# Transformer trunk with convolution module, sparse attention and gated feed-forward layers

A Trainium2 kernel in Tile, and a series of changes to it. Each change is traced through the code, then its result is given.

The kernel streams weights through rotating SBUF slots, splits them into high and low parts, and projects the gain-scaled activations on TensorE into PSUM, with the norm factor applied to the result. In `conv_module` the eight gated chunks go to three kinds of 31-tap depthwise convolution: chunks 0 and 2 on VectorE (`conv_dve`), chunks 1 and 3 on ScalarE and GpSimd (`conv_pool`, with `conv_share` taking the last taps of chunk 3), and chunks 4 to 7 as banded matmuls (`conv_pe`) whose layout is swapped through DRAM. `CONV_AT` lists the steps traced after each chunk, among them the shift, the `conv_pe` and `conv_share` convolutions, and the layer-norm steps `ln_stat`, `ln_sum`, `ln_tok` and `ph_sum`. The scheduler derives semaphores from tile accesses and gives each tag `bufs` slots. Calls of `after` add ordering edges on top, such as the one that puts every summing matmul behind `last["conv"]`.

## The inputs

The reference program's inputs, by name, type and shape:

~~~text
x: float32 [1, 512, 1024]
positions: int32 [512]
norm_mix: float32 [2, 1024]
norm_ffn: float32 [2, 1024]
ffn_w_in: float32 [2, 1024, 5632]
ffn_w_out: float32 [2, 2816, 1024]
conv_w_in: float32 [1, 1024, 2048]
conv_b_in: float32 [1, 2048]
conv_w_dw: float32 [1, 31, 1024]
conv_b_dw: float32 [1, 1024]
conv_ln_g: float32 [1, 1024]
conv_ln_b: float32 [1, 1024]
conv_w_out: float32 [1, 1024, 1024]
nsa_w_in: float32 [1, 1024, 2608]
nsa_q_gain: float32 [1, 64]
nsa_k_gain: float32 [1, 3, 64]
nsa_cmp_pos: float32 [1, 2, 32, 64]
nsa_cmp_w1: float32 [1, 2, 2048, 64]
nsa_cmp_b1: float32 [1, 2, 64]
nsa_cmp_w2: float32 [1, 2, 64, 64]
nsa_w_out: float32 [1, 1024, 1024]
s5_lam_re: float32 [0, 64, 64]
s5_lam_im: float32 [0, 64, 64]
s5_log_step: float32 [0, 64]
s5_b_re: float32 [0, 64, 64, 16]
s5_b_im: float32 [0, 64, 64, 16]
s5_c_re: float32 [0, 64, 16, 64]
s5_c_im: float32 [0, 64, 16, 64]
s5_d: float32 [0, 1024]
s5_w_glu: float32 [0, 1024, 2048]
s5_b_glu: float32 [0, 2048]
pool_w: float32 [0, 4, 256, 256]
pool_scale: float32 [0, 1024]
~~~

## The kernel

This version passes the check below. Parts that the changes do not touch are left out, as marked.

~~~python
import math
from contextlib import ExitStack
import numpy as np
import concourse.bass as bass
import concourse.tile as tile
from concourse import mybir
from concourse._compat import with_exitstack
F32 = mybir.dt.float32
F32R = mybir.dt.float32r
BF16 = mybir.dt.bfloat16
I32 = mybir.dt.int32
AF = mybir.ActivationFunctionType
ALU = mybir.AluOpType
AX = mybir.AxisListType
PSUM = bass.MemoryType.PSUM
P = 128
T = 512
D = 1024
NK = 8
FF = 2816
NF = 22
DH = 64
TAPS = 31
NCMP = 31
NEG = -1e30
RMS_EPS = 1e-6
LN_EPS = 1e-5
SCALE = DH ** -0.5
NGRP = 4
REP = 4
V_NM0, V_NF0, V_NM1, V_NF1 = 0, 8, 16, 24
V_BA, V_BG, V_BDW, V_LNG, V_LNB = 32, 40, 48, 56, 64
V_QG, V_QGP, V_KG, V_KGP = 72, 73, 74, 77
V_CB = 80
V_INVF, V_SGN, V_ISR, V_NISR = 82, 83, 84, 85
NVEC = 86
C_ID = 0
C_CADD = 128
C_CMUL = C_CADD + 256
NCST = C_CMUL + 128
N_MASK = 0
N_VM = 128
N_SEL = N_VM + 256
N_ST = N_SEL + 64
N_E = N_ST + 12
NNSA = N_E + 768
DVE_CONV = (0, 2)
POOL_CONV = (1, 3)
PE_CONV = (4, 5, 6, 7)
LN_ORDER = (0, 1, 2, 3)
WARM = 6
WARM0 = 10
MAN = {}
TAB_K = 0
PRELOAD = True
SUM_V = (0, 3)
NSA_HOOKS = ("", "", "a", "b", "", "", "", "lc")
LOADQ = "sync"
FIN7 = 7
FINA = True
UF_BUFS = 3
BAND_BUFS = 3
BAND_V = (3,)
QV_ORDER = (0, 1, 2, 3, 4, 5, 6, 7, 8, 9)
MIDS = {4: ("k2",), 5: ("k3",), 6: ("k4",), 7: ("k5",)}
POSTS = {4: ("qy0", "m"), 5: ("o",), 7: ("n0",)}
VHOOKS = ((("qy1", "n1"), ("n2", "n3"), ("p", "p0", "p1")), (("p2",), (), ()))
LATE = ("p3",)
LATE_AT = (0, 1, 2)
TAIL = ((), (), ())
BAND_OFF = -100000
CONV_AT = {5: ("s",), 6: ("c4",), 7: ("g0", "n0"),
           8: ("d3", "w", "n1", "c5", "m0", "m1", "c6", "g1", "n2", "n3", "c7", "m2", "m3", "t", "g2", "g3")}
AR_B = 1
NB_V = ()
DVE_SEQ = True
nln = len(LN_ORDER)
PH_B = 48
NPH = PH_B + 32
LN_PER = 1
FLIP_V = (1,)
SQB = 5
PMB = 4
Q2B = 3
STB = 3
SCB = 1
WARMS = {3: 3, 6: 9, 7: 4, "t": 2, "m": 7, "r": 9}
EVAC_V = ((), (1, 3))
W_AT = (6, 12)
FFN_H = (5, 7)
STK_P = (0,)
OUT_N = 256
OHA = 4
OLAG = 0
SPLIT = {7: 2}
SHARE = {3: 6}
EH = 2
T1B = 1
QA_TAG = "qsq"
VW = (304, 256)
# ... lines 101 to 111 left out
def trunk(ctx: ExitStack, tc: tile.TileContext, A, out):
    nc = tc.nc
    cst = ctx.enter_context(tc.tile_pool(name="cst", bufs=1))
    xp = ctx.enter_context(tc.tile_pool(name="xp", bufs=1))
    wp = ctx.enter_context(tc.tile_pool(name="wp", bufs=3))
    tp = ctx.enter_context(tc.tile_pool(name="tp", bufs=2))
    hx = [ExitStack()]
    hps = [hx[0].enter_context(tc.tile_pool(name="hp", bufs=1, reuse_waits="tile"))]
    cnt = [0]
    def nm(s):
        cnt[0] += 1
        return f"{s}_{cnt[0]}"
    units = []
    def add(name, i, cols):
        units.append((A[name][i], cols))
# ... lines 127 to 134 left out
    def add_ffn(l):
        for i in range(4):
            add("fw_s", l * 4 + i, 1024)
        for i in range(40):
            add("fw_in", l * 40 + i, 1024)
        for m in range(8):
            for i in range(2):
                add("fw_o8", l * 16 + m * 2 + i, 1024)
            add("fw_o6", l * 8 + m, 768)
# ... lines 144 to 161 left out
    def after(a, b):
        if b is not None:
            tc.add_manual_dep(a.ins, b.ins.name, mybir.DependencyInfo(
                mybir.DependencyClass.NoSync, mybir.DependencyReason.DATA), reason="order")
        return a
    state = {"next": 0}
    def w_dma(i):
        if i in raws or i >= len(units):
            return
        ap, cols = units[i]
        t = wp.tile([P, 1024], F32, tag="wr", name=f"wr{i}")
        nc.sync.dma_start(t[:, :cols], ap)
        raws[i] = t
    def w_hi(i):
        if i in split or i >= len(units):
            return
        w_dma(i)
        cols = units[i][1]
        hi = wp.tile([P, 1024], F32R, tag="wh", name=f"wh{i}", bufs=2)
        lo = wp.tile([P, 1024], F32R, tag="wl", name=f"wl{i}", bufs=2)
        after(nc.scalar.activation(hi[:, :cols], raws[i][:, :cols], AF.Copy), pin.get(AF))
        split[i] = (hi, lo)
    def w_lo(i=None):
        i = state["next"] if i is None else i
        if i in los or i >= len(units):
            return
        cols = units[i][1]
        hi, lo = split[i]
        after(nc.vector.tensor_tensor(lo[:, :cols], raws[i][:, :cols], hi[:, :cols], ALU.subtract), pin.get(ALU))
        los.add(i)
    def next_w(ahead=True):
        i = state["next"]
        w_hi(i)
        w_lo(i)
        state["next"] += 1
        if ahead:
            w_hi(i + 1)
        for k in range(i, i + 4):
            w_dma(k)
        return split[i]
    zb = cst.tile([P, T], BF16, name="zb")
    nc.vector.memset(zb, 0.0)
    if PRELOAD:
        dummy = cst.tile([P, 1], F32, name="dummy")
        nc.scalar.activation(dummy, zb[:, :1], AF.Copy)
    vec = cst.tile([P, NVEC], F32, name="vec")
    nc.sync.dma_start(vec, A["vec"])
    x = [xp.tile([P, T], F32, tag=f"x{m}", name=f"x{m}") for m in range(NK)]
# ... lines 210 to 215 left out
    cb = cx0.enter_context(tc.tile_pool(name="cb", bufs=1, side="right"))
    wtab = cb.tile([P, npe, 320], F32, name="wtab")
    i16 = cb.tile([P, 16], F32, name="i16")
    ph = cb.tile([P, NPH], F32, name="ph")
    wdw = cb.tile([P, NK * TAPS], F32, name="wdw")
    cc = cst.tile([P, NCST], F32, name="cc")
    def load_tables():
        for t, n in ((i16, "i16"), (cc, "cc"), (wtab, "wtab"), (wdw, "wdw"), (ph, "ph")):
            nc.sync.dma_start(t, A[n])
    ident = cc[:, C_ID:C_ID + 128]
    def v(col, n=1):
        return vec[:, col:col + n]
    ones1 = cst.tile([P, 1], F32, name="ones1")
    nc.gpsimd.memset(ones1, 1.0 / D)
    onesb = cst.tile([P, P], F32, name="onesb")
    nc.gpsimd.memset(onesb, 1.0 / D)
    halfpi = cst.tile([P, 1], F32, name="halfpi")
    nc.gpsimd.memset(halfpi, math.pi / 2)
    def mm3(ps, wh, wl, xh, xl, first, last):
        nc.tensor.matmul(ps, wh, xh, start=first, stop=False)
        nc.tensor.matmul(ps, wh, xl, start=False, stop=False)
        nc.tensor.matmul(ps, wl, xh, start=False, stop=last)
    def rsqrt(pool, a, rows, n, tag, eng=None):
        y = pool.tile([rows, n], F32, tag=tag + "y", name=nm("rsy"), bufs=1)
        t = pool.tile([rows, n], F32, tag=tag + "t", name=nm("rst"), bufs=1)
# ... lines 241 to 253 left out
    def warm(ps, n, behind=None):
        for _ in range(n):
            after(nc.tensor.matmul(ps, zb[:, :P], zb, start=True, stop=True), behind)
    hh, hl = [None] * NK, [None] * NK
    def split_x(m, gcol):
        hh[m] = hps[0].tile([P, T], F32R, tag=f"hh{m}", name=nm(f"hh{m}"))
        hl[m] = hps[0].tile([P, T], F32R, tag=f"hl{m}", name=nm(f"hl{m}"))
        g = v(gcol + m)
        nc.scalar.activation(hh[m], x[m], AF.Copy, scale=g)
        nc.vector.scalar_tensor_tensor(hl[m], x[m], g, hh[m], ALU.mult, ALU.subtract)
    def sum_x(m, acc, eng=None, on_v=False):
        sq = acc if m == 0 else tp.tile([P, T], F32, tag="sq", name=nm("sq"))
        if on_v:
            nc.vector.tensor_tensor(sq, x[m], x[m], ALU.mult)
        else:
            nc.scalar.activation(sq, x[m], AF.Square)
        if m > 0:
            (eng or nc.gpsimd).tensor_tensor(acc, acc, sq, ALU.add)
    def finish_x(m, gcol, acc, eng=None):
        split_x(m, gcol)
        sum_x(m, acc, eng)
    def fin(m):
        return nc.vector if m >= FIN7 else nc.gpsimd
    def new_acc():
        return tp.tile([P, T], F32, tag="acc", name=nm("acc"), bufs=1)
    def norm_a(acc, pool, tag):
        ps = pool.tile([P, T], F32, tag=tag, name=nm("ssq"))
        for t in range(4):
            nc.tensor.matmul(ps[:, t:t + 1], acc[:, t * P:(t + 1) * P], ones1, start=True, stop=True)
        a = tp.tile([P, 4], F32, tag="ra", name=nm("ra"))
        nc.vector.tensor_scalar(a, ps[:, :4], RMS_EPS, None, ALU.add)
        return rsqrt(tp, a, P, 4, "rs4")
    def norm_b(r, pool, tag):
        ps2 = pool.tile([P, T], F32, tag=tag, name=nm("rbc"))
        for t in range(4):
            nc.tensor.matmul(ps2[:, t * P:(t + 1) * P], r[:, t:t + 1].to_broadcast([P, P]), ident,
                             start=True, stop=True)
        R = tp.tile([P, T], F32, tag="Rb", name=nm("Rb"), bufs=1)
        nc.scalar.activation(R, ps2, AF.Copy)
        return R
    def proj_start(pool, tag, xh, xl, hooks=None, pre=None):
        hooks = hooks or {}
        pss = [pool.tile([P, T], F32, tag=tag, name=nm("pp")) for _ in range(4)]
# ... lines 297 to 312 left out
    def proj_tile(pool, tag, xh=None, xl=None, mid=None):
        xh, xl = xh or hh, xl or hl
        ps = pool.tile([P, T], F32, tag=tag, name=nm("pp"))
# ... lines 316 to 324 left out
    def conv_module():
        acc = new_acc()
        with ExitStack() as cx:
            cp = cx.enter_context(tc.tile_pool(name="cp", bufs=1, side="right"))
            ct = cx.enter_context(tc.tile_pool(name="ct", bufs=2, side="right"))
            pa = cx.enter_context(tc.tile_pool(name="pa", bufs=1, space=PSUM))
            px = ExitStack()
            pm = px.enter_context(tc.tile_pool(name="pm", bufs=4, space=PSUM))
            pc = px.enter_context(tc.tile_pool(name="pc", bufs=2, space=PSUM))
            warm(pc.tile([P, T], F32, tag="pc", name="warm"), WARM0)
            u = [cp.tile([P, 32 + T], F32, tag=f"u{i}", name=f"u{i}") for i in range(NK)]
# ... lines 336 to 340 left out
            def make_band(j, eng, late=False):
                t = cp.tile([P, 320, 16], F32, tag="bd", bufs=BAND_BUFS, name=f"bd{j}")
                b_ = eng.tensor_tensor(t, i16[:, None, :].to_broadcast([P, 320, 16]),
                                       wtab[:, j, :].unsqueeze(2).to_broadcast([P, 320, 16]), ALU.mult)
                if late:
                    tc.keep_in_program_order(b_)
                band[j] = t
            pend = [pm.tile([P, T], F32, tag="pm", name=nm("pp")) for _ in range(2)]
# ... lines 349 to 364 left out
            R = norm_b(norm_a(acc, pa, "pa"), pa, "pa")
            last = {}
            def glu(i, pA, pG):
                gr = ct.tile([P, T], F32, tag="A", bufs=3, name=f"gr{i}")
                nc.vector.tensor_tensor(gr, pG, R, ALU.mult)
                last["glu_act"] = nc.scalar.activation(gr, gr, AF.Sigmoid, bias=v(V_BG + i))
                ar = ct.tile([P, T], F32, tag="B", bufs=AR_B, name=f"ar{i}")
                nc.vector.tensor_tensor(ar, pA, R, ALU.mult)
# ... lines 373 to 375 left out
                else:
                    dst = u[i][:, 32:]
                last["glu"] = nc.vector.scalar_tensor_tensor(dst, ar, v(V_BA + i), gr, ALU.add, ALU.mult)
            def wtap(i, j):
                return wdw[:, i * TAPS + j:i * TAPS + j + 1]
            def conv_dve(i):
                c = pc.tile([P, T], F32, tag="pc", name=f"cv{i}")
                z = nc.vector.tensor_scalar(c, u[i][:, 2:2 + T], wtap(i, 0), v(V_BDW + i), ALU.mult, ALU.add)
                if DVE_SEQ:
                    after(z, last.get("dve"))
                for j in range(1, TAPS):
                    dst = vch[i] if j == TAPS - 1 else c
                    last["dve"] = nc.vector.scalar_tensor_tensor(dst, u[i][:, 2 + j:2 + j + T], wtap(i, j), c,
                                                                 ALU.mult, ALU.add)
                vt[i] = vch[i]
            def conv_share(i):
                c = sh["part", i] = pc.tile([P, T], F32, tag="pc", name=f"cs{i}")
                for j in range(TAPS - SHARE[i], TAPS):
                    first = j == TAPS - SHARE[i]
                    z = nc.vector.scalar_tensor_tensor(c, u[i][:, 2 + j:2 + j + T], wtap(i, j), sh["s"] if first else c,
                                                       ALU.mult, ALU.subtract if first else ALU.add)
                    if first:
                        after(z, last["dve"])
            def conv_pool(i):
                c = cp.tile([P, T], F32, tag=f"cq{i}", name=f"cq{i}")
                nc.gpsimd.tensor_scalar(c, u[i][:, 2:2 + T], wtap(i, 0), v(V_BDW + i), ALU.mult, ALU.add)
                for j in range(1, TAPS - SHARE.get(i, 0)):
                    t = ct.tile([P, T], F32, tag="ptap", bufs=3, name=nm("ptap"))
                    nc.scalar.activation(t, u[i][:, 2 + j:2 + j + T], AF.Copy, scale=wtap(i, j))
                    nc.gpsimd.tensor_tensor(c, c, t, ALU.add)
                vt[i] = c
            def views():
                z = tc.dram_tile([8, P, 64], F32, name=nm("swap"))
                return z.rearrange("r p t -> p r t"), z.rearrange("r (c g) t -> (r c) g t", g=8)
            def conv_pe_load(i):
                f = cp.tile([P, 8, 68], F32, tag="uf", bufs=UF_BUFS, name=f"uf{i}")
                nc.gpsimd.memset(f[:, :, :4], 0.0)
                chan, phase = views()
                nc.sync.dma_start(chan, u[i][:, 32:].rearrange("p (r t) -> p r t", r=8))
                nc.sync.dma_start(f[:, :, 4:], phase)
                return f
            def conv_pe(j, i, f):
                ce = f[:, :, 4:]
                chan, phase = views()
                nb = cp.tile([P, 8, 64], F32, tag="c", bufs=2, name=f"nb{i}")
                (nc.vector if i in NB_V else nc.gpsimd).tensor_tensor(
                    nb, ph[:, PH_B + 8 * j:PH_B + 8 * j + 8].unsqueeze(2).to_broadcast([P, 8, 64]),
                    sh["sp"][:, None, :].to_broadcast([P, 8, 64]), ALU.subtract)
                n = SPLIT.get(i, 8)
                for g0 in range(0, 8, n):
                    ps = pm.tile([P, n, 64], F32, tag="pm", name=f"cpe{i}")
                    for g in range(n):
                        for s in range(5):
                            for e in range(EH):
                                m = 8 // EH
                                b = (5 * (g0 + g) + s) * 8 + m * e
                                w = band[j][:, b:b + m, :].rearrange("p a b -> p (a b)")
                                last["conv"] = nc.tensor.matmul(
                                    ps[e * 64:e * 64 + 16 * m, g, :], w, f[:, g0 + g, 4 - s:68 - s],
                                    start=s == 0, stop=s == 4)
                    gs = slice(g0, g0 + n)
                    nc.vector.tensor_tensor(ce[:, gs], ps, nb[:, gs], ALU.add)
                    nc.sync.dma_start(phase[:, gs], ce[:, gs])
                    nc.scalar.activation(nb[:, gs], ce[:, gs], AF.Square)
                if j + BAND_BUFS < npe:
# ... lines 441 to 443 left out
                sh["g", i] = ce, nb, n
            sh = {}
            def by_phase(z):
                return z.rearrange("p (t r) -> p r t", r=8)
            def ln_shift(i):
                ps = pa.tile([P, T], F32, tag="pa", name="shift")
                nc.tensor.matmul(ps, onesb, vt[i], start=True, stop=True)
                s = ct.tile([P, T], F32, tag="s", name="s", bufs=1)
                nc.scalar.activation(s, ps, AF.Copy, scale=float(D / 128))
                s2 = cp.tile([P, 8, 64], F32, tag="c", bufs=2, name="s2")[:16]
                nc.scalar.activation(s2, by_phase(ps[:16]), AF.Copy, scale=float(D / 128))
                z = tc.dram_tile([8, 16, 64], F32, name=nm("swap"))
                nc.sync.dma_start(z.rearrange("r c t -> c r t"), s2)
                sp = cp.tile([P, 64], F32, name="sp")
                nc.sync.dma_start(sp, z.rearrange("r c t -> (r c) t"))
                sh["s"], sh["sp"] = s, sp
            def ln_stat(i):
                if i in SHARE:
                    z = nc.vector.tensor_tensor(vch[i], vt[i], sh["part", i], ALU.add)
                else:
                    z = nc.vector.tensor_tensor(vch[i], vt[i], sh["s"], ALU.subtract)
                after(z, last["glu"])
                q = ct.tile([P, T], F32, tag="A", name=f"lsq{i}", bufs=3)
                z = nc.scalar.activation(q, vch[i], AF.Square)
                after(z, last["glu_act"])
                return q
            def ln_sum(n, q):
                if n == 0:
                    sh["ps"] = pa.tile([P, T], F32, tag="pst", name="lnst", bufs=1)
                for e, z in enumerate((vch[LN_ORDER[n]], q)):
                    r0 = 64 * (n % 2) + 32 * e
                    z = nc.tensor.matmul(sh["ps"][r0:r0 + 32], onesb[:, :32], z, start=n < 2, stop=n >= nln - 2)
                    last["pe"] = after(z, last["conv"])
            def ph_sum(j):
                if j == 0:
                    sh["G"] = pm.tile([P, 8, 64], F32, tag="pm", name="lng")
                ce, q, n = sh["g", PE_CONV[j]]
                for g0 in range(0, 8, n):
                    gs = slice(g0, g0 + n)
                    for e, z in enumerate((ce, q)):
                        r0 = 64 * (j % 2) + 32 * e
                        z = nc.tensor.matmul(sh["G"][r0:r0 + 32, gs], ph[:, :32], z[:, gs], start=j < 2,
                                             stop=j >= npe - 2 and g0 + n == 8)
                        last["pe"] = after(z, last["conv"])
            def ln_tok():
                rows = ct.tile([P, 8, 64], F32, tag="ptap", name="rows", bufs=3)
                nc.scalar.activation(rows, by_phase(sh["ps"]), AF.Copy)
                ps = pm.tile([P, 4, 2, 2, 32], F32, tag="pm", name="lnrt")
                for b in range(4):
                    w = nc.tensor.transpose(ps[:, b].rearrange("p a b c -> p (a b c)"),
                                            rows[:, 2 * b:2 * b + 2].rearrange("p a t -> p (a t)"), ident)
                last["pe"] = w
                st = sh["st"] = ct.tile([P, 2, 4], F32, name="st4", bufs=1)
                nc.vector.tensor_reduce(st, ps[:, :, :, :, 0].rearrange("p t h e -> p e t h"), AX.X, ALU.add)
            def ln_rows():
                red = ct.tile([P, 64], F32, name="red", bufs=1)
                nc.vector.tensor_reduce(red, sh["G"].rearrange("p g t -> p t g"), AX.X, ALU.add)
                ps = pa.tile([P, 8], F32, tag="pst", name="lnpt", bufs=1)
                for o in range(2):
                    w = nc.tensor.matmul(ps[64 * o:64 * o + 64], red, ph[:, 32 + 8 * o:40 + 8 * o], start=True, stop=True)
                warm(sh["w"], WARMS["t"], w)
                st = sh["st"]
                nc.vector.tensor_tensor(st, st, ps.rearrange("p (e b) -> p e b", e=2), ALU.add)
                mean, msq = st[:, 0], st[:, 1]
                var = ct.tile([P, 4], F32, name="var4", bufs=1)
                nc.vector.scalar_tensor_tensor(var, mean, -1.0, mean, ALU.mult, ALU.mult)
                nc.vector.tensor_tensor(var, var, msq, ALU.add)
                nc.vector.tensor_scalar(var, var, 0.0, LN_EPS, ALU.max, ALU.add)
                rs = rsqrt(ct, var, P, 4, "lnr")
                for z in (mean, rs):
                    pb = (pm if z is mean else pa).tile([P, T], F32, tag="pm" if z is mean else "pa", name=nm("lnb"))
                    for b in range(4):
                        w = nc.tensor.matmul(by_phase(pb)[:, 2 * b:2 * b + 2], z[:, b:b + 1].to_broadcast([P, P]),
                                             ident.rearrange("p (a t) -> p a t", a=2), start=True, stop=True)
                    warm(sh["w"], WARMS["m" if z is mean else "r"], w)
                    if z is mean:
                        mb = ct.tile([P, T], F32, tag="s", name="mb", bufs=1)
                        nc.scalar.activation(mb, pb, AF.Copy)
                        for i in range(NK):
                            if i in PE_CONV:
                                vch[i] = cp.tile([P, T], F32, tag="c", bufs=2, name=f"c{i}")
# ... lines 525 to 529 left out
            def after_glu(i):
                if i in PE_CONV:
                    ups[i] = conv_pe_load(i)
                else:
                    with tc.high_priority(offset=-100000):
                        (conv_dve if i in DVE_CONV else conv_pool)(i)
            def at(i):
                for z in CONV_AT.get(i, ()):
# ... lines 538 to 541 left out
                    elif z == "w":
                        sh["w"] = pc.tile([P, T], F32, tag="pc", name="warm")
                    elif z[0] == "w":
                        warm(sh["w"], int(z[1:]), last["pe"])
                    elif z[0] == "d":
                        conv_share(int(z[1:]))
                    elif z[0] == "n":
                        sh[z] = ln_stat(LN_ORDER[int(z[1:])])
                    elif z[0] == "m":
                        ln_sum(int(z[1:]), sh["n" + z[1:]])
                    elif z[0] == "g":
                        ph_sum(int(z[1:]))
# ... lines 554 to 568 left out
            po = cx.enter_context(tc.tile_pool(name="po", bufs=6, space=PSUM, reuse_waits="tile"))
            ah, al = [], []
            def ln_out(i):
                nc.vector.tensor_tensor(vch[i], vch[i], rs, ALU.mult)
                y = ct.tile([P, T], F32, tag="A", bufs=3, name=f"lny{i}")
                if i == 0:
                    box["a"] = [cp.tile([P, NK, T], F32R, tag="bd", bufs=BAND_BUFS, name=f"a{s}") for s in range(2)]
# ... lines 576 to 589 left out
    def ffn(acc, gnext):
        with ExitStack() as cx:
            fp = cx.enter_context(tc.tile_pool(name="fp", bufs=1, side="right", reuse_waits="tile"))
            ft = cx.enter_context(tc.tile_pool(name="ft", bufs=2, side="right", reuse_waits="tile"))
            pm = cx.enter_context(tc.tile_pool(name="fpm", bufs=6, space=PSUM, reuse_waits="tile"))
            pa = cx.enter_context(tc.tile_pool(name="fpa", bufs=2, space=PSUM, reuse_waits="tile"))
            box = {}
            def norm_1():
                box["r"] = norm_a(acc, pa, "pa")
            def norm_2():
                box["R"] = norm_b(box["r"], pa, "pa")
            pss = proj_start(pm, "pm", hh, hl, {FFN_H[0]: norm_1, FFN_H[1]: norm_2})
            R = box["R"]
            ah, al = [], []
            def act(f, pG, pU):
                g = ft.tile([P, T], F32, tag="g", name=nm("g"))
                nc.vector.tensor_tensor(g, pG, R, ALU.mult)
                nc.scalar.activation(g, g, AF.Silu)
                y = ft.tile([P, T], F32, tag="y", name=nm("y"))
                nc.vector.tensor_tensor(y, pU, R, ALU.mult)
                nc.vector.tensor_tensor(y, y, g, ALU.mult)
                h_ = fp.tile([P, T], F32R, tag=f"ah{f}", name=nm("ah"))
                l_ = fp.tile([P, T], F32R, tag=f"al{f}", name=nm("al"))
# ... lines 613 to 623 left out
            for m in range(NK):
                ps = pm.tile([P, T], F32, tag="pm", name=nm("fo"))
# ... lines 626 to 640 left out
    def rope_tables():
        cosT = cst.tile([P, T], F32, name="cosT")
        sinT = cst.tile([P, T], F32, name="sinT")
        pos = tp.tile([P, T], I32, tag="sq", name="pos")
        nc.gpsimd.dma_start(pos, A["positions"].partition_broadcast(P))
        pf = tp.tile([P, T], F32, tag="sq", name="posf")
        n = tp.tile([P, T], F32, tag="sq", name="ropen")
# ... lines 648 to 663 left out
    def nsa(acc, cosT, sinT, gnext):
        cx = ExitStack()
        def pool(cxx, name, bufs, **kw):
            return cxx.enter_context(tc.tile_pool(name=name, bufs=bufs, **kw))
        ap_ = pool(cx, "ap", 1, side="right", reuse_waits="tile")
        mask = ap_.tile([P, T], F32, name="mask")
# ... lines 670 to 672 left out
        def consts(p):
            z = qk.tile([P, T], F32, tag="q2", name="cn", bufs=Q2B)
            nc.sync.dma_start(z[:, :256], A["cn"][:, N_VM:N_VM + 256])
            ez = [qk.tile([64, T], F32, tag=t, name=nm("cne"), bufs=b) for t, b in (("q2", Q2B), ("sc", 1))]
            for i in range(2):
                nc.sync.dma_start(ez[i][:, :384], A["cn"][:64, N_E + 384 * i:N_E + 384 * i + 384])
            sel = p.tile([P, 76], F32, name="sel")
            nc.sync.dma_start(sel, A["cn"][:, N_SEL:N_E])
            nc.sync.dma_start(mask[:, 384:], A["cn"][:, N_MASK:N_MASK + 128])
            er = p.tile([64, 6, P], F32R, name="er")
            def split_c():
                for i in range(2):
                    nc.scalar.activation(er[:, 3 * i:3 * i + 3], ez[i][:, :384].rearrange("p (a b) -> p a b", a=3), AF.Copy)
            rots = []
            for i in range(2):
                r_ = p.tile([P, T], F32, name=nm("rot"))
# ... lines 689 to 691 left out
        def qk_rs(C, ps, n, scale=1.0):
            p = C["p"]
            a = p.tile([P, T], F32, tag=QA_TAG, name=nm("qa"), bufs=SQB if QA_TAG == "qsq" else 1)
            nc.scalar.activation(a, ps, AF.Copy)
            pt = p2.tile([P, 4, n], F32, tag="p2", name=nm("qat"))
            for t in range(4):
                nc.tensor.matmul(pt[:, t, :], a[:, t * P:(t + 1) * P], C["sel"][:, 64:64 + n], start=True, stop=True)
            b = p.tile([P, 4 * n], F32, tag="qb", name=nm("qb"))
            nc.vector.tensor_scalar(b, pt.rearrange("p t n -> p (t n)"), RMS_EPS, None, ALU.add)
            y = rsqrt(p, b, P, 4 * n, "qr")
            y2 = p.tile([P, 4, 2, 32], F32, tag="qy2", name=nm("qy2"))
# ... lines 703 to 705 left out
            py = p2.tile([P, T], F32, tag="p2", name=nm("qyt"))
            for t in range(4):
                nc.tensor.transpose(py[:64, t * P:(t + 1) * P], y2[:, t].rearrange("p a n -> p (a n)"), ident)
            ys = p.tile([64, T], F32R, tag="qys", name=nm("qys"), bufs=2)
# ... lines 710 to 712 left out
        def qk_norm(C, q, c, y, dst, pp, tag):
            bc = pp.tile([P, T], F32, tag=tag, name=nm("bc"))
            after(nc.tensor.matmul(bc, C["er"][:, c, :], y, start=True, stop=True), pin.get("pe"))
            if dst is None:
                nc.vector.tensor_tensor(q, q, bc, ALU.mult)
            else:
                d, s = dst
                nc.vector.tensor_tensor(d, s(q), s(bc), ALU.mult)
# ... lines 721 to 729 left out
        def load_w1(c):
            t = ap_.tile([P, 2, 8, DH], F32, tag="w1v", name=f"w1_{c}", bufs=2)
            getattr(nc, LOADQ).dma_start(t, A["cw1"][c])
            w1[c] = t
        kr = [qk.tile([P, 16, 2, 32], F32, tag="S", name=f"kr{c}", bufs=STB) for c in range(2)]
        kb = {}
        C = consts(kp)
        w2 = kp.tile([P, 2, DH], F32, name="w2")
        def loads():
            for c in (1, 0):
                load_w1(c)
                for par in range(2):
                    nc.gpsimd.dma_start(w2[par * 64:par * 64 + 64, c], A["cw2"][c])
        ks, oT = [], []
        box = {}
        def norm_1():
            box["r"] = norm_a(acc, p2, "p2")
        def norm_2():
            box["R"] = norm_b(box["r"], p2, "p2")
        def nsa_hooks():
            f = {"l": loads, "c": C["split"], "a": norm_1, "b": norm_2}
            hs = {}
            for i, z in enumerate(NSA_HOOKS):
                fs = [f[q] for q in z]
                hs[i] = lambda fs=fs: [g() for g in fs]
            return hs
        pss = proj_start(px, "px", hh, hl, nsa_hooks())
        rt, R = box["r"], box["R"]
        def to_cmp(c, a):
            return kr[c][:, :, a, :].rearrange("p q n -> p n q")
        def cmp_move(c):
            kb[c] = qk.tile([P, 8, 2, 66], F32, tag="S", name=f"kb{c}", bufs=STB)
            for par in range(2):
                nc.gpsimd.dma_start(kb[c][:, :, par, 64:], A["cpos"][:, c])
                for o in range(2):
                    src = kr[c][par * 64:par * 64 + 64].rearrange("p (q o) a n -> p q o (a n)", o=2)[:, :, o, :]
                    nc.sync.dma_start(kb[c][o * 64:o * 64 + 64, :, par, :64], src)
        def seq16(t):
            return t.rearrange("p (n q) -> p n q", q=16)
        def post_1(q, gc):
            sq = kp.tile([P, T], F32, tag="qsq", name=nm("qsq"), bufs=SQB)
            nc.scalar.activation(sq, q, AF.Square)
            nc.scalar.activation(q, q, AF.Copy, scale=v(gc))
            rot = C["rots"][rot_n[0] % 2]
# ... lines 774 to 778 left out
        def post_2(q, rot):
            t1 = kp.tile([P, T], F32, tag="t1", name=nm("t1"), bufs=T1B)
            nc.gpsimd.tensor_tensor(t1, rot, sinT, ALU.mult)
            nc.vector.tensor_tensor(q, q, cosT, ALU.mult)
            nc.vector.tensor_tensor(q, q, t1, ALU.add)
        def ssq(ps, cs, sqs, n):
            for c, sq in zip(cs, sqs):
                g, k = c % 4, c // 4
                nc.tensor.matmul(ps[32 * g:32 * g + 32], C["sel"][:, 32 * k:32 * k + 32], sq, start=k == 0,
                                 stop=c + 4 >= n)
        def k_evac(c, ps):
            q = ap_.tile([P, T], F32, tag=f"kst{c}", name=nm("kraw"))
            nc.vector.tensor_tensor(q, ps, R, ALU.mult)
            ks.append(q)
            if c == 0:
                box["k"] = p2.tile([P, T], F32, tag="O", name="ksq", bufs=1)
            box["kz", c] = post_1(q, V_KG + c // 2)
        def k_post(c):
            if c in (3, 5):
                cs = range(4) if c == 3 else (4, 5)
                ssq(box["k"], cs, [box["kz", i][0] for i in cs], 6)
            post_2(ks[c], box["kz", c][1])
        def q_evac(j, ps):
            q = op.tile([P, T], F32, tag=f"o{j}", name=nm("qraw"))
            nc.vector.tensor_tensor(q, ps, R, ALU.mult)
            oT.append(q)
            box["qz", j] = post_1(q, V_QG)
        def q_post(j):
            g, jj = divmod(j, 4)
            if jj == 3:
                box["q", g] = p2.tile([P, T], F32, tag="O", name=nm("psq"), bufs=1)
                ssq(box["q", g], range(4), [box["qz", 4 * g + i][0] for i in range(4)], 4)
            post_2(oT[j], box["qz", j][1])
        def q_norm(j):
            qk_norm(C, oT[j], j % 4, box["qy", j // 4], None, p2, "p2")
        def k_move(c):
            k2s = []
            for par in range(2):
                hs = slice(par * 64, par * 64 + 64)
                k2 = qk.tile([P, T], F32, tag="q2", name=nm("k2"), bufs=Q2B)
                for half in range(2):
                    nc.sync.dma_start(k2[half * 64:half * 64 + 64], ks[c][hs])
                k2s.append(k2)
            box["k2", c] = k2s
        def k_stack(c):
            br, a = divmod(c, 2)
            kl = ap_.tile([P, T], F32R, name=f"kl{br}{a}")
            klo[br, a] = kl
            for par in range(2):
# ... lines 828 to 830 left out
                t = ap_.tile([P, T], F32R, tag=tag, name=nm("kst"))
# ... lines 832 to 834 left out
        def cmp_mlp(c):
            z = p2.tile([P, 65], F32, tag="p2", name=nm("z"))
# ... lines 837 to 841 left out
            hid = kp.tile([P, 2, 32], F32, name=f"hid{c}")
            nc.gpsimd.memset(hid, 0.0)
            cb = kp.tile([P, 1], F32, name=f"cb{c}")
# ... lines 845 to 847 left out
            t = kp.tile([P, 2, 31], F32, name=f"gt{c}")
# ... lines 849 to 855 left out
        def cmp_out(c):
            hid = box["hid", c]
            for a in range(2):
                pks = [p2.tile([P, DH], F32, tag="p2", name=nm("pk")) for _ in range(1 + c)]
                if c == 0:
                    pk = pks[0]
                    for par in range(2):
                        hs = slice(par * 64, par * 64 + 64)
                        nc.tensor.matmul(pk[hs, :32], w2[hs, 0, :], hid[hs, a, :], start=True, stop=True)
                    kc = ap_.tile([P, 64], F32, name=f"kcb{a}")
                    nc.gpsimd.memset(kc, 0.0)
# ... lines 867 to 870 left out
                else:
                    h4 = kp.tile([P, 4, 32], F32, tag="h4", name=nm("h4"))
                    nc.vector.tensor_copy(h4, hid[:, a:a + 1, :].to_broadcast([P, 4, 32]))
                    for par in range(2):
                        hs = slice(par * 64, par * 64 + 64)
                        nc.tensor.matmul(pks[par], h4[hs].rearrange("p r n -> p (r n)"), w2[hs, 1, :],
                                         start=True, stop=True)
                    for jj in range(2):
                        vm = kp.tile([P, P], F32, tag="vm", name=nm("vm"))
# ... lines 880 to 882 left out
                        vch_ = ap_.tile([P, P], F32R, name=f"vch{a}{jj}")
                        vcl_ = ap_.tile([P, P], F32R, name=f"vcl{a}{jj}")
# ... lines 885 to 889 left out
        def q_pair(p):
            a = p // 2
            sc = qk.tile([P, 4, 2, 64], F32, tag="sc", name=nm("sc"), bufs=1)
            def move(jj):
                q = oT[2 * p + jj]
                box["q2", jj] = []
                for par in range(2):
                    hs = slice(par * 64, par * 64 + 64)
                    q2 = qk.tile([P, T], F32, tag="q2", name=nm("q2"), bufs=Q2B)
                    for half in range(2):
                        nc.sync.dma_start(q2[half * 64:half * 64 + 64], q[hs])
                    box["q2", jj].append(q2)
            def stacks(jj):
                j = 2 * p + jj
                S2 = qk.tile([P, 1088], F32R, tag="S", name=nm("St"), bufs=STB)
                for par in range(2):
                    ls = slice(64 - par * 64, 128 - par * 64)
                    q2 = box["q2", jj][par]
                    S = S2[:, par * T:par * T + T]
# ... lines 909 to 914 left out
            def scores(jj):
                q = oT[2 * p + jj]
                ps = pmt[0].tile([P, 4, 64], F32, tag=pmt[1], name=nm("psc"))
                for t in range(4):
                    nc.tensor.matmul(ps[:, t, :], q[:, t * P:(t + 1) * P], kcb[a], start=True, stop=True)
                nc.vector.scalar_tensor_tensor(
                    sc[:, :, jj, :], ps, -1.0,
                    cc[:, C_CADD:C_CADD + 256].rearrange("p (t n) -> p t n", t=4), ALU.mult, ALU.add)
            def soft_a():
                s3 = sc.rearrange("p t j (h n) -> p (t j h) n", h=2)
                m = qk.tile([P, 16], F32, tag="cm", name=nm("cm"), bufs=2)
                nc.vector.tensor_reduce(m, s3, AX.X, ALU.max)
                nc.vector.tensor_tensor(s3, s3, m.unsqueeze(2).to_broadcast([P, 16, 32]), ALU.subtract)
                sf = sc.rearrange("p t j n -> p (t j n)")
                nc.scalar.activation(sf, sf, AF.Exp)
            def soft_b():
# ... lines 931 to 935 left out
                l = qk.tile([P, 16], F32, tag="cl", name=nm("cl"), bufs=2)
# ... lines 937 to 944 left out
            def trans():
                pt = pmt[0].tile([P, T], F32, tag=pmt[1], name=nm("pct"))
                for t in range(4):
                    nc.tensor.transpose(pt[:, t * P:(t + 1) * P], sc[:, t].rearrange("p j n -> p (j n)"), ident)
                ph = q3.tile([P, T], F32R, tag="pch", name=nm("pch"))
                pl = q3.tile([P, T], F32R, tag="pcl", name=nm("pcl"))
# ... lines 951 to 979 left out
        def k_norm(c):
            qk_norm(C, ks[c], c, box["ky"], None if c > 1 else (to_cmp(0, c), seq16), p2, "p2")
        nrt = ap_.tile([P, 4], F32, name="nrt")
        nc.vector.tensor_scalar(nrt, rt, -1.0, None, ALU.mult)
        vf = {}
        gates = ap_.tile([P, 4, 48], F32, name="gates")
# ... lines 986 to 994 left out
        def v_evac(hf, pst):
            br = 1 + hf
            z = vf[br] = ap_.tile([P, 4, 256], F32, tag="w1v", name=f"v{br}", bufs=2)
# ... lines 998 to 1024 left out
        def run(*zs):
            for z in zs:
                if z in extra:
                    extra[z]()
        def v_half(hf, *hooks):
            w = VW[hf]
            pst = [px.tile([P, w], F32, tag="px", name=nm("pv")) for _ in range(4)]
            for i, (k0, n) in enumerate(((0, 3), (3, 3), (6, 2))):
                wn = next_w(hf == 0 or i < 2)
                v_mm(wn, pst, k0, n, w)
                run(*hooks[i])
            v_evac(hf, pst)
        def sigm():
            g2 = gates.rearrange("p a b -> p (a b)")
            nc.vector.tensor_scalar(g2, g2, 80.0, None, ALU.min)
            nc.scalar.activation(g2, g2, AF.Exp)
            nc.vector.tensor_scalar(g2, g2, 1.0, None, ALU.add)
            nc.vector.reciprocal(g2, g2)
        last = 1
        for z in QV_ORDER[2:]:
            if z < 8:
                ps = proj_tile(px, "px", mid=lambda z=z: run(*MIDS.get(z, ())))
                if last is not None:
                    q_post(last)
                run(f"q{z}", *POSTS.get(z, ()))
                q_evac(z, ps)
                last = z
            else:
                if last is not None:
                    q_post(last)
                    last = None
                v_half(z - 8, *VHOOKS[z - 8])
                if z == 8:
# ... lines 1058 to 1066 left out
        def offs(t):
            return P * t * (t + 1) // 2
        def begin(j, par, br):
            U = dict(j=j, par=par, br=br)
            U["P"] = q3.tile([P, 1280], F32, tag="Pm", name=nm("Pm"), bufs=PMB)
            U["mx"] = qk.tile([P, 4], F32, tag="mx", name=nm("mx"), bufs=4)
            U["sm"] = qk.tile([P, 4], F32, tag="sm", name=nm("sm"), bufs=4)
            return U
        def scores(U, t):
# ... lines 1076 to 1085 left out
            ps = pS.tile([P, T], F32, tag="S", name=nm("S"))
            nc.tensor.matmul(ps[:, :n], stk[:, tq], ks_[:, :n], start=True, stop=False)
            at_["pe"] = nc.tensor.matmul(ps[:, :n], stk[lo, tq], kl[lo, :n], start=False, stop=True)
            Pt = U["P"][:, offs(t):offs(t) + w]
            at_[ALU] = nc.vector.tensor_tensor_reduce(Pt, ps[:, :w], mask[:, T - w:], 1.0, 3e38, ALU.add, ALU.min, mx)
# ... lines 1091 to 1102 left out
        def flip(U, kc):
            n = T - P * kc
            pt = p2.tile([P, T], F32, tag="p2", name=nm("T"))
# ... lines 1106 to 1108 left out
            U[kc] = box["q4"].tile([P, n], F32, tag=f"t{kc}", name=nm("t"), bufs=4)
# ... lines 1110 to 1114 left out
        def values(Us, kc):
            j, br = Us[0]["j"], Us[0]["br"]
            a = j // 4
            if br == 1 and kc == 3:
                ob["o"] = p2.tile([P, T], F32, tag="O", name=nm("O"), bufs=1)
                ph, pl = pcT[j // 2]
                ch, cl = vcb[a, j % 2]
                mm3(ob["o"], ch, cl, ph, pl, True, False)
            o = ob["o"]
            last = br == 2 and kc == 0
            for par in range(2):
                g = slice((2 * a + par) * DH, (2 * a + par + 1) * DH)
                nc.tensor.matmul(o[par * 64:par * 64 + 64, P * kc:], vf[br][:, kc, g], Us[par][kc], start=False,
                                 stop=last)
            if last:
                z = op.tile([P, T], F32, tag=f"o{j}", name=nm("o"))
# ... lines 1131 to 1135 left out
        N = len(us)
        fill_ = []
        U = {}
        def run_fill():
            if fill_:
                fill_.pop(0)()
        def s_part(n, half, t):
            u = U[n][half]
            scores(u, t + 1)
            scores(u, t)
            weigh(u, t)
        def flips(n, half):
            for kc in (3 - 2 * half, 2 - 2 * half):
                for u in U[n]:
                    flip(u, kc)
        def vals(n, half):
            for kc in (3 - 2 * half, 2 - 2 * half):
                values(U[n], kc)
        def start(n):
            nonlocal fill_
            j, br = us[n]
            U[n] = [begin(j, par, br) for par in range(2)]
            if n % 4 == 0 and n // 4 + 1 < 4:
                fill_ = q_pair(n // 4 + 1)
        def late(i):
            pin["pe"] = at_.get("pe")
            run(*TAIL[i])
            pin.clear()
# ... lines 1164 to 1172 left out
        def split_o(pl):
            j = len(oh)
            h_ = pl.tile([P, T], F32R, name=nm("oh"))
            l_ = pl.tile([P, T], F32R, name=nm("ol"))
            nc.scalar.activation(h_, oT[j], AF.Copy)
            nc.vector.tensor_tensor(l_, oT[j], h_, ALU.subtract)
            oh.append(h_)
            ol.append(l_)
        oha = pool(qx, "oha", 1, side="right", **rw)
        box["q4"] = pool(sx, "q4", 4, side="right", **rw)
        for n in range(1, N + 1):
            S = 1 < n < N
# ... lines 1185 to 1221 left out
    def man(k):
        if k not in MAN:
            return ExitStack()
        return tc.manual_schedule(engines={getattr(nc, e).engine for e in MAN[k]} if MAN[k] else None)
# ... lines 1226 to 1236 left out
def _constants():
# ... lines 1238 to 1250 left out
    for t in range(4):
        tok = t * P + p
        ok = (16 * n[None, :] + 31 <= tok[:, None]) & (n[None, :] < NCMP)
        c[:, C_CADD + 64 * t:C_CADD + 64 * t + 64] = np.tile(np.where(ok, 0.0, NEG), (1, 2))
# ... lines 1255 to 1265 left out
    return c, z, np.tile(np.eye(16, dtype=np.float32), (8, 1)), ph
def _layout(a):
# ... lines 1268 to 1271 left out
    def cols(v):
        return v.reshape(-1, P).T
# ... lines 1274 to 1280 left out
    def dup(v):
        return np.concatenate([v, v])
# ... lines 1283 to 1297 left out
    for n, i in enumerate(PE_CONV):
        o["ph"][:, PH_B + 8 * n:PH_B + 8 * n + 8] = np.tile(bdw[i], (8, 1))
# ... lines 1300 to 1311 left out
    def start_units(w):
        return w.reshape(4, 2, P, T).transpose(0, 2, 1, 3).reshape(4, P, 1024)
    def tiles(w):
        n = w.shape[1] // P
        return w.reshape(NK, P, n, P).transpose(2, 1, 0, 3).reshape(n, P, 1024)
    def pairs(w, half):
        n = half // P
        w = w.reshape(w.shape[0], 2, n, P).transpose(0, 2, 1, 3)
        return w.reshape(w.shape[0], 2 * half)
# ... lines 1321 to 1354 left out
def kernel(**inputs):
# ... lines 1356 to 1359 left out
    aps = {k: nc.dram_tensor(k, a.shape, mybir.dt.from_np(a.dtype), kind="ExternalInput").ap()
           for k, a in arrays.items()}
    out = nc.dram_tensor("outT", (NK, P, T), F32, kind="ExternalOutput").ap()
# ... lines 1363 to 1368 left out
~~~

## The check

Each version is built for the chip and then run in the instruction-level simulator with its race detector on. The run must end, and the outputs must be finite and agree with the reference within bounds. A version can fail by a data race (a PSUM bank conflict among them), a semaphore race, a deadlock, NaN or inf, wrong values, a read of memory that it has not written, or a refusal by the build. The simulator fills memory that was never written with NaN and refuses most reads of bytes that still belong to an earlier tile. Tile gives a tile its slot at its first write; tiles of one tag take their slots in the order in which the code first writes them, while other ready work may be reordered; a deadlock over slots is found when the kernel is built.

## Change 1, to the kernel above

~~~diff
--- before.py
+++ after.py
@@ -69,11 +69,10 @@
 LATE_AT = (0, 1, 2)
 TAIL = ((), (), ())
 BAND_OFF = -100000
-CONV_AT = {5: ("s",), 6: ("c4",), 7: ("g0", "n0"),
-           8: ("d3", "w", "n1", "c5", "m0", "m1", "c6", "g1", "n2", "n3", "c7", "m2", "m3", "t", "g2", "g3")}
+CONV_AT = {5: ("s",), 6: ("c4",), 7: ("g0",),
+           8: ("d3", "w", "c5", "c6", "g1", "c7", "n0", "n1", "n2", "m0", "m1", "n3", "m2", "m3", "t", "g2", "g3")}
 AR_B = 1
 NB_V = ()
-DVE_SEQ = True
 nln = len(LN_ORDER)
 PH_B = 48
 NPH = PH_B + 32
@@ -93,7 +92,7 @@
 OHA = 4
 OLAG = 0
 SPLIT = {7: 2}
-SHARE = {3: 6}
+SHARE = {3: 8}
 EH = 2
 T1B = 1
 QA_TAG = "qsq"
@@ -380,9 +379,7 @@
                 return wdw[:, i * TAPS + j:i * TAPS + j + 1]
             def conv_dve(i):
                 c = pc.tile([P, T], F32, tag="pc", name=f"cv{i}")
-                z = nc.vector.tensor_scalar(c, u[i][:, 2:2 + T], wtap(i, 0), v(V_BDW + i), ALU.mult, ALU.add)
-                if DVE_SEQ:
-                    after(z, last.get("dve"))
+                nc.vector.tensor_scalar(c, u[i][:, 2:2 + T], wtap(i, 0), v(V_BDW + i), ALU.mult, ALU.add)
                 for j in range(1, TAPS):
                     dst = vch[i] if j == TAPS - 1 else c
                     last["dve"] = nc.vector.scalar_tensor_tensor(dst, u[i][:, 2 + j:2 + j + T], wtap(i, j), c,
@@ -450,7 +447,7 @@
                 nc.tensor.matmul(ps, onesb, vt[i], start=True, stop=True)
                 s = ct.tile([P, T], F32, tag="s", name="s", bufs=1)
                 nc.scalar.activation(s, ps, AF.Copy, scale=float(D / 128))
-                s2 = cp.tile([P, 8, 64], F32, tag="c", bufs=2, name="s2")[:16]
+                s2 = ct.tile([16, 8, 64], F32, tag="ptap", name="s2", bufs=3)
                 nc.scalar.activation(s2, by_phase(ps[:16]), AF.Copy, scale=float(D / 128))
                 z = tc.dram_tile([8, 16, 64], F32, name=nm("swap"))
                 nc.sync.dma_start(z.rearrange("r c t -> c r t"), s2)
~~~

The change delays `ln_stat` for LN index 0, reorders the steps at 8, gives `conv_share` eight taps of chunk 3, drops the `DVE_SEQ` edge and moves `s2` to tag `ptap`. Two things are to be checked: whether `s2` can take a `ptap` slot behind the `conv_pool` taps without a circular wait, and whether every `A` and `c` slot is released by a reader that can run before its next tile.

`ptap` has 3 slots. Its tiles in code order are 30 taps from `conv_pool(1)`, 22 from `conv_pool(3)` (`range(1, 31 - 8)`), then `s2`, and later `rows`. ScalarE writes each tap from `u[i]`, and `nc.gpsimd.tensor_tensor(c, c, t, ALU.add)` is its one reader. No tap reads `s2`, `sp` or `nb`, so all 52 drain. `s2` then takes a slot, and its DMA into `z` frees it. Its 16 partitions match `by_phase(ps[:16])`.

Tag `c` passes `nb4` to `nb7` through 2 slots. `nb6` needs `nb4`, last read by `ph_sum(0)`, which is traced while `last["conv"]` is the end of `conv_pe(4)`; this also frees `uf4` for `uf7`. `nb7` needs `nb5`, read by `ph_sum(1)` behind the matmuls of `conv_pe(6)`, which read no `nb` tile.

In `A`, each `gr` ends inside its own `glu`. Steps `n0`, `n1`, `n2` fill the 3 slots, and the fourth `lsq` takes the one that `ln_sum(0)` frees. That sum waits for `conv_pe(7)`, which uses no `A` tile. No wait closes on itself.

Verdict: it passes the check.

Result: the version passed the check.

## Change 2, to the kernel above

~~~diff
--- before.py
+++ after.py
@@ -380,9 +380,7 @@
                 return wdw[:, i * TAPS + j:i * TAPS + j + 1]
             def conv_dve(i):
                 c = pc.tile([P, T], F32, tag="pc", name=f"cv{i}")
-                z = nc.vector.tensor_scalar(c, u[i][:, 2:2 + T], wtap(i, 0), v(V_BDW + i), ALU.mult, ALU.add)
-                if DVE_SEQ:
-                    after(z, last.get("dve"))
+                nc.vector.tensor_scalar(c, u[i][:, 2:2 + T], wtap(i, 0), v(V_BDW + i), ALU.mult, ALU.add)
                 for j in range(1, TAPS):
                     dst = vch[i] if j == TAPS - 1 else c
                     last["dve"] = nc.vector.scalar_tensor_tensor(dst, u[i][:, 2 + j:2 + j + T], wtap(i, j), c,
@@ -450,7 +448,7 @@
                 nc.tensor.matmul(ps, onesb, vt[i], start=True, stop=True)
                 s = ct.tile([P, T], F32, tag="s", name="s", bufs=1)
                 nc.scalar.activation(s, ps, AF.Copy, scale=float(D / 128))
-                s2 = cp.tile([P, 8, 64], F32, tag="c", bufs=2, name="s2")[:16]
+                s2 = ct.tile([16, 8, 64], F32, tag="ptap", name="s2", bufs=3)
                 nc.scalar.activation(s2, by_phase(ps[:16]), AF.Copy, scale=float(D / 128))
                 z = tc.dram_tile([8, 16, 64], F32, name=nm("swap"))
                 nc.sync.dma_start(z.rearrange("r c t -> c r t"), s2)
~~~

The change removes the ordering edge between the two `conv_dve` chains and allocates `s2` as a 16-partition tile of tag `ptap` instead of a slice of a tag `c` tile. Two things are to be checked: whether the `conv_dve` accumulators in `pc` stay correct and obtain their slots without that edge, and whether `s2` can take its `ptap` slot behind the `conv_pool` taps without a circular wait.

Tag `pc` has 2 slots, first written by `warm`, `cv0`, `cv2`, `cs3` and the later `warm`. Each `conv_dve` call owns its `c`: the `tensor_scalar` writes all 512 columns with tap 0 and the bias, 29 operations read and rewrite `c`, and the last writes `vch[i]`. The accesses to `c` order each chain, and neither reads the other's tile. `c` is the only PSUM tensor input, as the Trainium skill's page "PSUM — Partial Sum Buffer" demands of VectorE. The first `warm` has no reader, so its slot returns after 10 matmuls. Two interleaved chains then hold both slots, and each frees its own at tap 30. `cs3`, behind `last["dve"]`, and the later `warm` follow.

`ptap` has 3 slots and carries 30 taps of chunk 1, 24 of chunk 3, then `s2`, and later `rows`. The GpSimd add frees every tap, and no tap reads `s2` or what comes from it, `sp` and `nb`. `s2` needs 8 × 64 × 4 = 2,048 bytes, the size of a tap, and its DMA frees it. Both places hold.

Verdict: it passes the check.

Result: the version passed the check.

## Change 3, on top of change 1

~~~diff
--- before.py
+++ after.py
@@ -418,6 +418,7 @@
                 (nc.vector if i in NB_V else nc.gpsimd).tensor_tensor(
                     nb, ph[:, PH_B + 8 * j:PH_B + 8 * j + 8].unsqueeze(2).to_broadcast([P, 8, 64]),
                     sh["sp"][:, None, :].to_broadcast([P, 8, 64]), ALU.subtract)
+                q = ct.tile([P, 8, 64], F32, tag="A", bufs=3, name=f"cq{i}")
                 n = SPLIT.get(i, 8)
                 for g0 in range(0, 8, n):
                     ps = pm.tile([P, n, 64], F32, tag="pm", name=f"cpe{i}")
@@ -433,12 +434,12 @@
                     gs = slice(g0, g0 + n)
                     nc.vector.tensor_tensor(ce[:, gs], ps, nb[:, gs], ALU.add)
                     nc.sync.dma_start(phase[:, gs], ce[:, gs])
-                    nc.scalar.activation(nb[:, gs], ce[:, gs], AF.Square)
+                    nc.scalar.activation(q[:, gs], ce[:, gs], AF.Square)
                 if j + BAND_BUFS < npe:
                     make_band(j + BAND_BUFS, nc.vector if j + BAND_BUFS in BAND_V else nc.gpsimd)
                 vt[i] = u[i][:, 32:].rearrange("p (r t) -> p r t", r=8)
                 nc.sync.dma_start(vt[i], chan)
-                sh["g", i] = ce, nb, n
+                sh["g", i] = ce, q, n
             sh = {}
             def by_phase(z):
                 return z.rearrange("p (t r) -> p r t", r=8)
~~~

The change writes the squares of each `conv_pe` result to a new tile `q` of tag `A`, and `ph_sum` reads that tile instead of `nb`. Two things are to be checked: whether the three `A` slots can serve the `gr`, `q` and `lsq` tiles in code order without a circular wait, and whether `q` holds the square of every group of `ce` before `ph_sum` reads it.

Tag `A` has 3 slots. Each `gr` is freed by the last VectorE operation of its own `glu`. `cq4` is read by `ph_sum(0)` at step 7, behind the end of `conv_pe(4)`, and `cq5` by `ph_sum(1)`, behind `conv_pe(6)`. Those matmuls read `band[j]` and `f`, no `A` tile, so both sums can run and `cq7` finds a slot.

The first `lsq` follows `cq7` and takes the slot of `cq5`. `ln_sum(0)` reads that `lsq` and `vch[0]` behind `conv_pe(7)`; it needs no later `lsq`, so it can issue ahead of the next square and hand the slot on. `ph_sum(2)` and `ph_sum(3)` need `cq6`, `cq7` and `lng`, whose slot `ph_sum(0)` already took, so neither waits for an `lsq`.

For chunks 4 to 6, `n` is 8 and one `Square` writes `q[:, 0:8]`. For chunk 7, `n` is 2, and the slices at 0, 2, 4 and 6 cover all 8 groups. Each follows the add into the same `ce[:, gs]`, and `ph_sum` reads the same `q`, so every element is written first.

Verdict: it passes the check.

Result: the version passed the check.

## Change 4, on top of change 2

~~~diff
--- before.py
+++ after.py
@@ -93,7 +93,7 @@
 OHA = 4
 OLAG = 0
 SPLIT = {7: 2}
-SHARE = {3: 6}
+SHARE = {3: 8}
 EH = 2
 T1B = 1
 QA_TAG = "qsq"
@@ -448,7 +448,7 @@
                 nc.tensor.matmul(ps, onesb, vt[i], start=True, stop=True)
                 s = ct.tile([P, T], F32, tag="s", name="s", bufs=1)
                 nc.scalar.activation(s, ps, AF.Copy, scale=float(D / 128))
-                s2 = ct.tile([16, 8, 64], F32, tag="ptap", name="s2", bufs=3)
+                s2 = cp.tile([P, 8, 64], F32, tag="c", bufs=2, name="s2")[:16]
                 nc.scalar.activation(s2, by_phase(ps[:16]), AF.Copy, scale=float(D / 128))
                 z = tc.dram_tile([8, 16, 64], F32, name=nm("swap"))
                 nc.sync.dma_start(z.rearrange("r c t -> c r t"), s2)
~~~

The change raises the taps of chunk 3 done by `conv_share` from six to eight and puts `s2` back into a tag `c` tile sliced to 16 partitions. Two things are to be checked: whether `conv_pool` and `conv_share` together apply each of the 31 taps exactly once, and whether `s2` and the `nb` tiles can pass through the two `c` slots without a circular wait.

With `SHARE[3]` at 8, `conv_pool(3)` applies tap 0 with the bias in its `tensor_scalar`, then `range(1, 23)`: taps 0 to 22, 23 in all. `conv_share(3)` runs `range(23, 31)`: taps 23 to 30, 8 in all. 23 + 8 = 31 with no overlap. `first` holds only at `j == 23`, so `sh["s"]` is subtracted once, and `ln_stat` adds the two parts.

Tag `c` has 2 slots for `s2`, `nb4`, `nb5`, `nb6`, `nb7` in code order, and later `c4` to `c7`. Only 16 partitions of `s2` are written, and only those are read. `nb4` takes the second slot once `sp` has arrived through `z`. `nb5` takes the slot of `s2`, whose reader is the DMA into `z`.

`nb6` needs `nb4`, read by `ph_sum(0)` at step 7, while `last["conv"]` is still the end of `conv_pe(4)`. `nb7` needs `nb5`, read by `ph_sum(1)`; `"g1"` stands between `"c6"` and `"c7"`, so its edge names `conv_pe(6)`, whose matmuls read no `nb` tile. No slot's return waits for its next owner.

Verdict: it passes the check.

Result: the version passed the check.

## Change 5, on top of change 3

~~~diff
--- before.py
+++ after.py
@@ -69,8 +69,8 @@
 LATE_AT = (0, 1, 2)
 TAIL = ((), (), ())
 BAND_OFF = -100000
-CONV_AT = {5: ("s",), 6: ("c4",), 7: ("g0",),
-           8: ("d3", "w", "c5", "c6", "g1", "c7", "n0", "n1", "n2", "m0", "m1", "n3", "m2", "m3", "t", "g2", "g3")}
+N8 = ("w", "n0", "n1", "n2", "n3", "m0", "m1", "m2", "m3", "t", "g0", "g1", "g2", "g3")
+CONV_AT = {5: ("s",), 6: ("c4",), 8: ("d3", "c5", "c6", "c7") + N8}
 AR_B = 1
 NB_V = ()
 nln = len(LN_ORDER)
@@ -92,7 +92,7 @@
 OHA = 4
 OLAG = 0
 SPLIT = {7: 2}
-SHARE = {3: 8}
+SHARE = {3: 6}
 EH = 2
 T1B = 1
 QA_TAG = "qsq"
~~~

The change moves every `ph_sum` behind all `conv_pe`, `ln_stat` and `ln_sum` steps and `ln_tok`, and returns `conv_share` to six taps. Two things are to be checked: whether `ph_sum(0)` can release the `uf` slot that `uf7` needs before the last `conv_pe` matmul, and whether the `cq` and `lsq` tiles of `A` can get slots given that `lnrt` precedes `lng` in `pm`.

Tag `uf` has 3 slots for `uf4` to `uf7`. `conv_pe` leaves `ce = f[:, :, 4:]` in `sh["g", i]`, so the last reader of `uf4` is a matmul of `ph_sum(0)`. Each of these carries `after(z, last["conv"])`. Now `"g0"` follows `"c7"`, so `last["conv"]` is the final matmul of `conv_pe(7)`.

The circle closes. The `memset` that first writes `uf7` waits for a slot. `uf4`, `uf5` and `uf6` hold all 3 until `ph_sum(0)`, `ph_sum(1)` and `ph_sum(2)` have read them. Those sums wait for the final matmul of `conv_pe(7)`, and that matmul reads `uf7`. No slot can ever return, so the build finds a deadlock.

The second place holds another circle. `cq4`, `cq5` and `cq6` fill the 3 `A` slots until `ph_sum`. `ph_sum(0)` writes `lng`, behind `lnrt` in `pm`. `lnrt` needs every `lsq`, and these queue behind `cq7` for an `A` slot. It is not met first: `cq7` is written only after matmuls that need `uf7`.

Verdict: it deadlocks.

Result: the version deadlocked.

~~~text
DeadlockException: Deadlock detected!
Tile uf7_1155 (needed by I-1156, InstMemset from kernel.py::409) is waiting for a slot of tag 'uf' of pool 'cp' (bufs=3); all of that tag's slots are held by uf4_864, uf5_949, uf6_1113.
Tile wh20_1613 (needed by I-1615, InstActivation from kernel.py::181) is waiting for a slot of tag 'wh' of pool 'wp' (bufs=2); all of that tag's slots are held by wh18_1119, wh19_1573.
Tile wr23_1656 (needed by I-1657, InstDMACopy from kernel.py::172) is waiting for a slot of tag 'wr' of pool 'wp' (bufs=3); all of that tag's slots are held by wr20_1122, wr21_1576, wr22_1616.
If the tiles on a line above must be live at the same time, raise bufs= for their tag or give some of them another tag.
  line 1361, in kernel: with tile.TileContext(nc, schedule_with_timeline_sim=True) as tc:
~~~

## Change 6, on top of change 3

~~~diff
--- before.py
+++ after.py
@@ -69,8 +69,8 @@
 LATE_AT = (0, 1, 2)
 TAIL = ((), (), ())
 BAND_OFF = -100000
-CONV_AT = {5: ("s",), 6: ("c4",), 7: ("g0",),
-           8: ("d3", "w", "c5", "c6", "g1", "c7", "n0", "n1", "n2", "m0", "m1", "n3", "m2", "m3", "t", "g2", "g3")}
+N8 = ("w", "n0", "n1", "n2", "n3", "m0", "m1", "m2", "m3", "t", "g0", "g1", "g2", "g3")
+CONV_AT = {5: ("s",), 6: ("c4",), 8: ("d3", "c5", "c6", "c7") + N8}
 AR_B = 1
 NB_V = ()
 nln = len(LN_ORDER)
@@ -439,7 +439,7 @@
                     make_band(j + BAND_BUFS, nc.vector if j + BAND_BUFS in BAND_V else nc.gpsimd)
                 vt[i] = u[i][:, 32:].rearrange("p (r t) -> p r t", r=8)
                 nc.sync.dma_start(vt[i], chan)
-                sh["g", i] = ce, q, n
+                sh["g", i] = ce, nb, n
             sh = {}
             def by_phase(z):
                 return z.rearrange("p (t r) -> p r t", r=8)
~~~

The change moves every `ph_sum` behind the `conv_pe`, `ln_stat` and `ln_sum` steps and `ln_tok`, and hands `ph_sum` the tile `nb` instead of `q`. Two things are to be checked: whether `nb` holds the squares of `ce` when `ph_sum` sums it, and whether the `uf` and `c` slots that later `conv_pe` chunks need can be released before `ph_sum(0)`'s place behind the last convolution matmul.

`nb` is written once, by `nc.gpsimd` because `NB_V` is empty, as the `ph` bias minus `sh["sp"]`. The `Square` goes to `q`, yet `sh["g", i] = ce, nb, n`. `ph_sum` would therefore sum bias minus shift where `ln_rows` expects squares, and `msq` would be wrong. Only a run shows values; slots are resolved when the kernel is built, so the second place is met first.

`uf` has 3 slots, held by `uf4`, `uf5` and `uf6`; `c` has 2, held by `nb4` and `nb5`. `ph_sum(0)` reads `uf4` through `ce` as well as `nb4`, and `ph_sum(1)` reads `uf5` and `nb5`. Both carry `after(z, last["conv"])`, and with every `"g"` step traced behind `"c7"` that edge names the final matmul of `conv_pe(7)`.

The `memset` of `uf7` waits for a `uf` slot, that slot for its `ph_sum`, the sum for the last matmul of `conv_pe(7)`, and that matmul for `uf7`, which it reads. `nb6` waits for `nb4` or `nb5` behind the same edge. No slot can return: a deadlock.

Verdict: it deadlocks.

Result: the version deadlocked.

~~~text
DeadlockException: Deadlock detected!
Tile uf7_1149 (needed by I-1150, InstMemset from kernel.py::409) is waiting for a slot of tag 'uf' of pool 'cp' (bufs=3); all of that tag's slots are held by uf4_858, uf5_943, uf6_1107.
Tile wh20_1609 (needed by I-1611, InstActivation from kernel.py::181) is waiting for a slot of tag 'wh' of pool 'wp' (bufs=2); all of that tag's slots are held by wh18_1113, wh19_1569.
Tile wr23_1652 (needed by I-1653, InstDMACopy from kernel.py::172) is waiting for a slot of tag 'wr' of pool 'wp' (bufs=3); all of that tag's slots are held by wr20_1116, wr21_1572, wr22_1612.
Tile nb6_1253 (needed by I-1254, InstTensorTensor from kernel.py::418) is waiting for a slot of tag 'c' of pool 'cp' (bufs=2); all of that tag's slots are held by nb4_980, nb5_1164.
[cut]
~~~
